# A change to a kernel

A Trainium2 kernel in raw Bass. Each change is traced through the code before it is run; then its result is given, and at the end why.

## The inputs

From the reference program:

~~~python
D_MODEL = 1024
BATCH = 1
SEQ = 512
DEPTH = 1
HEAD_DIM = 64
MIX_WIDTH = D_MODEL
N_GROUPS = 4
GROUP_WIDTH = MIX_WIDTH // N_GROUPS
HEADS_PER_GROUP = GROUP_WIDTH // HEAD_DIM
FOX_HEADS = HEADS_PER_GROUP
MOBA_HEADS = HEADS_PER_GROUP
SB_HEADS = HEADS_PER_GROUP
SWA_HEADS = HEADS_PER_GROUP
SWA_KV_HEADS = SWA_HEADS // 2
SWA_KV_WIDTH = SWA_KV_HEADS * HEAD_DIM
QUERY_BLOCK = 128
MOBA_BLOCK = 256
MOBA_TOPK = 3
MOBA_QUERY_CHUNK = 32
SWA_WINDOW = 128
NUM_BUCKETS = 32
REL_MAX_DISTANCE = 1024
RMS_EPS = 1e-6
FORGET_BIAS_INIT = 2.0
NEG_INF = -1e30
ATTN_SCALE = HEAD_DIM ** -0.5
SPLIT_SIZES = (
    GROUP_WIDTH, GROUP_WIDTH, GROUP_WIDTH, FOX_HEADS, GROUP_WIDTH,
    GROUP_WIDTH, GROUP_WIDTH, GROUP_WIDTH, GROUP_WIDTH,
    GROUP_WIDTH, GROUP_WIDTH, GROUP_WIDTH, GROUP_WIDTH,
    GROUP_WIDTH, SWA_KV_WIDTH, SWA_KV_WIDTH, GROUP_WIDTH,
)
IN_WIDTH = sum(SPLIT_SIZES)
N_NSA_HEADS = 8
N_KV_HEADS = 2
GQA_GROUP = N_NSA_HEADS // N_KV_HEADS
N_BRANCHES = 3
def setup_inputs(seed=0):
    out = dict(first_inputs(seed))
    for name, value in second_inputs(seed + 1).items():
        if name != "x":
            out[name + "_2"] = value
    return out
def setup_inputs(seed=0):
    import zlib
    import numpy as np
    out = dict(_drawn_inputs(seed))
    spreads = {}
    factors = {'norm_gain': 5.256,
     'b_forget': 5.201,
     'fox_qk_gain': 8.0,
     'moba_qk_gain': 8.0,
     'swa_qk_gain': 8.0,
     'sinks': 64.0,
     'rel_bias': 6.99,
     'cmp_pos_k_2': 64.0,
     'gmlp_ln_b_2': 200.0,
     'rel_bias_2': 39.853,
     'norm_mix_pre_2': 8.0,
     'norm_mix_post_2': 21.85,
     'norm_ffn_pre_2': 8.0,
     'norm_ffn_post_2': 25.487,
     'cmp_w1_k_2': 8.0,
     'cmp_w2_k_2': 8.0,
     'cmp_pos_v_2': 8.0,
     'cmp_w1_v_2': 7.229,
     'cmp_w2_v_2': 4.146,
     'gmlp_ln_g_2': 64.0,
     'gmlp_b_s_2': 53.232}
    for name, (base, spread) in spreads.items():
        noise = np.random.default_rng([zlib.crc32(name.encode()), seed]).standard_normal(out[name].shape)
        drawn = base * np.exp(spread * noise) if base else spread * noise
        out[name] = jnp.asarray(drawn.astype(out[name].dtype))
    for name, factor in factors.items():
        out[name] = (out[name] * factor).astype(out[name].dtype)
    return out
~~~

## The kernel

This version passes the check below. Parts that the changes do not touch are left out, as marked.

~~~python
from contextlib import ExitStack
import numpy as np
import concourse.bass as bass
from concourse import mybir
F32 = mybir.dt.float32
F32R = mybir.dt.float32r
BF16 = mybir.dt.bfloat16
ALU = mybir.AluOpType
ACT = mybir.ActivationFunctionType
AX = mybir.AxisListType
P = 128
SEQ = 512
D = 1024
NT = SEQ // P
KD = D // P
HD = 64
EPS = 1e-6
LN_EPS = 1e-5
MASK = -1e30
FLOOR = -1e29
QSCALE = HD ** -0.5
FF = 2816
NCMP = 31
RING = 6
SPINS = (3, 5, 3)
X_ORDER = (0, 2, 1, 3)
FQ, FV, FG = 0, 512, 772
MQ, MV, MG = 1028, 1540, 1796
SQ_, SV, SG_ = 2052, 2564, 2820
WQ, WG = 3076, 3588
CHUNKS1 = [
    [(FQ, 512)],
    [(FV, 260)],
    [(MQ, 512)],
    [(MV, 256), (SV, 256)],
    [(SQ_, 512)],
    [(WQ, 512)],
    [(FG, 256), (MG, 256)],
    [(SG_, 256), (WG, 256)],
]
CHUNKS2 = [[(512, 384), (1280, 24)], [(0, 512)], [(896, 384)], [(1816, 512)], [(1304, 512)]]
W_OUT = [[(0, 512)], [(512, 512)]]
GU_CHUNKS = FF // 256
PLAIN = 2
OPS = ("A11", "S1", "S2", "S3", "A12", "A22", "S4")
UNITS = (0, 1, 2, 3, 0, 4, 1)
OP_SLOTS = 4
LO_BY_DVE = (1, 3)
N_OPS = len(OPS) * (GU_CHUNKS - PLAIN)
DOWN_TILES = FF // P
HALVES = {"out2": (1, 0)}
BY_ROWS = {("out2", 1): 3, ("down", DOWN_TILES - 1): 2}
TOKEN_AT = (0, 1, 3, 2)
TOKEN_IN = (0, 1, 2, 0)
FULL = [[(3, 0, 4)], [(2, 0, 3), (0, 0, 1)], [(1, 0, 2)]]
BAND = [[(1, 0, 2), (2, 1, 2)], [(3, 2, 2), (0, 0, 1)]]
KEYS = [[0], [1, 3], [2]]
KEY_COLS = {0: 0, 1: 512, 3: 896, 2: 1024}
def rel_bucket_of(dist, max_distance):
    half = 16
    d = np.maximum(dist, 0)
    ratio = np.log(np.maximum(d, half).astype(np.float32) / np.float32(half)).astype(np.float32)
    large = half + (ratio / np.float32(np.log(max_distance / half)) * np.float32(half)).astype(np.int32)
    return np.where(d < half, d, np.minimum(large, 31))
def one_hot(dist, valid, max_distance):
    out = np.zeros((33, len(dist)), np.float32)
    b = rel_bucket_of(dist, max_distance)
    out[b[valid], np.nonzero(valid)[0]] = 1.0
    out[32, ~valid] = MASK
    return out
def constants():
    i = np.arange(P)
    tri = (i[:, None] <= i[None, :]).astype(np.float32)
    d_full = 511 - np.arange(640)
    d_band = 255 - np.arange(384)
    b, j = np.divmod(np.arange(1024), 64)
    d_cmp = 16 * (29 - j) + b + 1
    return {
        "ident": np.eye(P, dtype=np.float32),
        "tri_ones": np.concatenate([tri, np.ones((P, 384), np.float32)], 1),
        "suffix": np.ascontiguousarray(tri.T),
        "causal": np.where(i[None, :] > i[:, None], np.float32(-MASK), np.float32(0)),
        "strict": np.where(i[:, None] >= i[None, :], np.float32(MASK), np.float32(0)),
        "hot_full": one_hot(d_full, d_full >= 0, 1024),
        "hot_band": one_hot(d_band, (d_band >= 0) & (d_band < 128), 1024),
        "hot_t5": one_hot(d_full, d_full >= 0, 128),
        "hot_cmp": one_hot(d_cmp, d_cmp >= 0, 128),
    }
def slots_and_groups():
    groups, first = [], {}
    s = 0
    for phase, chunks in (("in1", CHUNKS1), ("out1", W_OUT), ("in2", CHUNKS2), ("out2", W_OUT)):
# ... lines 93 to 110 left out
def halves(phase):
    return HALVES.get(phase, (0, 1))
def k_tile(phase, n):
    return 4 * halves(phase)[n // 4] + n % 4
HEAD_COUNT = {"fox": 4, "moba": 4, "swa": 4, "slc": 8, "win": 8}
# ... lines 116 to 196 left out
LAGGED = {("S", "qt"): 0, ("T", "S"): 1, ("O", "T"): 2, ("qt", "qb"): 3, ("F", "sp_b"): 4, ("OS", "F"): 5, ("CS", "cmpkv"): 6,
# ... lines 198 to 201 left out
PLAN = {'lags': (3, 2, 3, 0, 3, 2, 0, 3, 2, 0, 1, 0, 2, 5, 0, 8, 0, 4, 3, 1, 0, 0, 2, 0, 1, 0, 1), 'norm_fox': (42, 11, 7, 5), 'logf': 63, 'C': (84, 4), 'fox': (83, 8, 3, 7, 10), 'norm_moba': (104, 8, 3, 21), 'moba': (130, 7, 6, 4, 11), 'qt_sb': (162, 3), 'sb': (174, 11, 3, 8, 12, 18, 3, 29), 'norm_swa': (196, 6, 4, 11), 'swa': (232, 5, 1, 5, 10), 'gates1': (234, 260), 'gx_out1': (237, -13), 'xt_out1': (256, 0), 'out1': (69,), 'qt_cmp': (41, 4), 'gates2': 38, 'blocks': 55, 'hidden': (64, 65, 67, 69), 'hid_t': (67, 72), 'cmpkv': 70, 'qt_q': (63, 2), 'qt_slc': (67, 4), 'qt_win': (105, 6), 'cmp': (77, 3, 3, 5, 6), 'slc': (88, 6, 2, 6, 10), 'win': (136, 6, 2, 6, 10), 'gelu': (135, 158), 'gm_a': (138, 4), 'gm_b': (146, 5), 'gm_w': (144, 13), 'gm': (162, 6), 'xt_out2': (182, 1), 'out2': (46, 43, 51, 45), 'pow_fox': (0, 1, 0, 0), 'pow_moba': (0, 0, 0, 0), 'pow_swa': (0, 2, 0, 2)}
def make_timeline(first, n_slots):
    tl = []
    def hi_lo(s):
        if s + 4 < n_slots and (s + 4 < first["down", 0] or s >= first["down", 0]):
            tl.append(("split", s + 4))
    def mm(phase, c, n, per=1):
        for j in range(per):
            hi_lo(first[phase, c] + n * per + j)
        tl.append(("mm", phase, c, n))
    def quarter(phase, c, n, t):
        if t == 0:
            mm(phase, c, n)
        else:
            tl.append(("mq", phase, c, n, t))
# ... lines 217 to 222 left out
    before, held, given = {}, [], {}
    def order(step):
        return 0.5 if step[:2] == ("qt", "cmp") else rank[step[0]]
    def on(q, *steps):
        before.setdefault(q, []).extend(steps)
    def softmax_head(q, name, h, plan, pace, lag_t, lag_o):
        for g in range(len(plan)):
            on(q + pace * g, ("S", name, h, g))
            on(q + pace * g + lag_t, ("T", name, h, g))
            on(q + pace * g + lag_o, ("O", name, h, g))
    def heads(name, plan, start, period, pace, lag_t, lag_o):
        for h in range(HEAD_COUNT[name]):
            softmax_head(start + period * h, name, h, plan, pace, lag_t, lag_o)
    for name in ("fox", "moba", "swa"):
        start, step, lag_b, lag_q = PLAN["norm_" + name]
# ... lines 238 to 262 left out
    def flush(q, product=None):
        def ready(step):
            for other in follows(step):
                if other not in given:
                    return False
                pair = (step[0], other[0])
                if pair in LAGGED and q < given[other] + PLAN["lags"][LAGGED[pair]]:
                    return False
            return True
        held.extend(sorted(before.pop(q, []), key=order))
        moved = True
        while moved:
# ... lines 275 to 299 left out
    def out_product(phase, after, begun):
        hf = halves(phase)[1]
        for c in range(2):
            for n in range(KD):
                if c == 0 and n == begun and after:
                    tl.extend(("gx", phase, t, hf) for t in range(2))
                if (phase, c) == ("out2", 1) and n >= 4:
                    tl.extend([("mm", phase, c, n)] if n < KD - 1 else [])
                    if n == 4:
                        tl.extend(("split", first["gu", 0] + j) for j in range(3))
                elif c or n >= begun:
                    mm(phase, c, n)
# ... lines 312 to 318 left out
                if c == 1 and after:
                    if n == 3:
                        tl.extend(("gx", after, t, 0) for t in range(NT))
                    for t in {4: (0,), 5: (1, 2), 6: (3,)}.get(n, ()):
                        tl.append(("xt", after, t, 0))
            if phase == "out1" or c == 0:
                tl.append(("ev", phase, c))
            if phase == "out2" and c == 0:
                tl.append(("gains",))
                tl.extend(("sqa", t) for t in range(NT))
    tl.extend([("zero", "fox"), ("spin", 0), ("gain_cols",), ("spin", 1)])
    tl.extend(("xp", "in1", t, 0) for t in X_ORDER)
    tl.extend([("spin", 2), ("split", 0), ("xt", "in1", 0, 0), ("xt", "in1", 1, 0), ("split", 1)])
    tl.extend([("xt", "in1", 2, 0), ("xt", "in1", 3, 0), ("split", 2), ("split", 3)])
    for c in range(len(CHUNKS1)):
        for k in range(KD):
            for t in range(NT):
                flush(4 * (8 * c + k) + t, ("in1", c, k))
            if (c, k) == (0, 2):
                tl.extend(("xp", "in1", t, 1) for t in X_ORDER)
                tl.extend(("xt", "in1", q, 1) for q in range(4))
            if (c, k) == (0, 3):
                tl.extend(("sq", "in1", t) for t in range(NT))
                tl.append(("ms", "in1", 0))
            if (c, k) == (0, 4):
                tl.append(("hots",))
            if (c, k) == (0, 6):
                tl.extend([("rows",), ("rows_out",)])
            if (c, k) == (0, 7):
                tl.append(("zero", "moba"))
            if (c, k) == (1, 2):
                tl.extend([("cmp_rows",), ("cmp_rows_out",)])
    rest(256, "out1", PLAN["out1"])
    out_product("out1", "in2", len(PLAN["out1"]))
# ... lines 353 to 363 left out
    start, step, lag_t, lag_b, lag_o = PLAN["cmp"]
# ... lines 365 to 374 left out
        start, step = PLAN[name]
# ... lines 376 to 379 left out
    for c in range(len(CHUNKS2)):
        for k in range(KD):
            if c == 0 and k == 0:
                tl.extend([("gx", "in2", 0, 1), ("gx", "in2", 1, 1)])
            for t in range(NT):
                flush(4 * (8 * c + k) + t, ("in2", c, k))
            if c == 0 and k < 3:
                for t in ((0,), (1,), (2, 3))[k]:
                    tl.append(("xt", "in2", t, 1))
                    if t < 2:
                        tl.append(("gx", "in2", t + 2, 1))
                if k == 2:
                    for t in range(NT):
                        tl.append(("sq", "in2", t))
                    tl.append(("ms", "in2", 0))
    rest(160, "out2", PLAN["out2"])
    out_product("out2", None, len(PLAN["out2"]))
    def finish(t):
        return [("sq", "mix", t), ("ms", "mix", t), ("yg", t)]
    row = [("mm", "out2", 1, KD - 1)] + [("mq", "out2", 1, KD - 1, t) for t in range(1, NT)]
    tl.extend([row[0]] + finish(0))
    tl.extend([row[1], ("gx", "gu", 0, 0)] + finish(1) + [("ycopy", 0)])
    tl.extend([row[2], ("gx", "gu", 1, 0)] + finish(2) + [("xt", "gu", 0, 0), ("xt", "gu", 1, 0), ("ycopy", 1)])
    tl.extend([row[3], ("gx", "gu", 2, 0)] + finish(3) + [("ycopy", 2), ("gx", "gu", 3, 0)])
    tl.extend([("mh", "gu", 0, 0, 0), ("xt", "gu", 2, 0), ("ycopy", 3)])
    tl.extend([("mh", "gu", 0, 1, 0), ("xt", "gu", 3, 0), ("split", first["gu", 0] + 3), ("mh", "gu", 0, 2, 0)])
    tl.append(("gx", "gu", 0, 1))
    for n in range(3):
        hi_lo(first["gu", 0] + n)
        tl.append(("mh", "gu", 0, n, 1))
        for t in ((0,), (1,), (2, 3))[n]:
            if t + 1 < NT:
                tl.append(("gx", "gu", t + 1, 1))
            tl.append(("xt", "gu", t, 1))
    def forms(n):
        if n < N_OPS and OPS[n % 7][0] == "S":
            tl.append(("form", n))
    for c in range(PLAIN):
        for k in range(0 if c else 3, KD):
            mm("gu", c, k)
            if c == 0 and 2 < k < 7:
                tl.extend([("res", k - 3), ("sq", "gu", k - 3)])
            if c == 0 and k == 6:
                tl.append(("ms", "gu"))
            if c == 0 and k == 7:
                tl.extend([("token", 0), ("token", 1)])
            if c == 1 and k < 2:
                tl.append(("token", 2 + k))
            if c == 1 and k == 3:
                tl.append(("ev", "gu", 0))
                forms(1)
                tl.append(("operand", 0))
            if c == 1 and k == 5:
                forms(2)
                tl.append(("operand", 1))
            if c == 1 and k == 6:
                forms(3)
                tl.append(("operand", 2))
        if c:
            tl.append(("ev", "gu", c))
    for n in range(N_OPS):
        c, q = PLAIN + n // 7, n % 7
        forms(n + 4)
        if n + 3 < N_OPS:
            tl.append(("operand", n + 3))
        tl.append(("seventh", n))
        if q == 0 and c > PLAIN:
            tl.append(("second", c - 1))
        if q == 1:
            if c > PLAIN:
                tl.append(("ev", "gu", c - 1))
            tl.append(("keep", c))
        if q == 3:
            tl.append(("sum2", c))
        if q == 4:
            tl.append(("sum3", c))
        if q == 5:
            tl.append(("first", c))
        if q == 6:
            tl.append(("first_act", c))
        if n >= N_OPS - 4:
            tl.append(("act", n - (N_OPS - 4)))
        if n == N_OPS - 1:
            tl.extend(("split", first["down", 0] + j) for j in range(4))
    tl.extend([("second", GU_CHUNKS - 1), ("ev", "gu", GU_CHUNKS - 1)])
    for kt in range(DOWN_TILES):
        if 4 <= kt + 2 < DOWN_TILES:
            tl.append(("act", kt + 2))
        mm("down", kt, 0, 2)
    for t in range(NT):
        tl.extend([("sq", "ffn", t), ("yf", t, 0), ("ms", "ffn", t), ("yf", t, 1), ("post", "ffn", t)])
    tl.insert(tl.index(("qa", "swa", 0)), ("zero", "swa"))
    return tl
def hybrid_two_block_kernel(nc, a, c, out):
    groups, first, n_slots = slots_and_groups()
    timeline = make_timeline(first, n_slots)
    nth, seen = {}, {}
    def kind(step):
        k = step[0]
        if k == "hidden" and step[2]:
            return "hidden_b"
        return {"S": "sc", "Z": "sc", "C": "sc", "CS": "sc", "hidden": "sc", "gm": "sc", "cmpkv": "sc",
                "T": "tr", "F": "tr", "CT": "tr", "hid_t": "tr", "qt": "tr", "gm_w": "tr",
                "OS": "o", "O": "o", "CO": "o", "qa": "ms", "gm_a": "ms"}.get(k, k)
    for step in timeline:
# ... lines 485 to 487 left out
    with ExitStack() as ctx:
        def sem(name):
            return ctx.enter_context(nc.semaphore(name))
        BASE = 16512
        raw_half = [n_part if phase != "down" else chunk % 2 for phase, chunk, n_part, _, _ in groups]
        def at(name, kb, shape, dtype=F32):
            return nc.alloc_sbuf_tensor_at(name, [P] + shape, dtype, offset=BASE + int(kb * 1024))
        XT = at("XT", 0, [KD, 2, SEQ], F32R)
        WR = at("WR", 32, [RING, 2, 512], F32R)
        RAW = at("RAW", 56, [2, 4, 512])
# ... lines 498 to 508 left out
        ONES_AT = 117.75 + 456 / 256
        V_AT = int((139 - ONES_AT) * 256)
# ... lines 511 to 562 left out
        GG = at("GG", 159, [D])
        XG = at("XG", 175, [NT, D])
        YG = at("YG", 191, [NT, D])
# ... lines 566 to 569 left out
        TT = at("TT", 168, [4, 4, 2, 256], F32R)
        AT = TT.rearrange("p i k x n -> p (i k x n)").rearrange("p (j x n) -> p j x n", j=8, x=2)
        RAW_B = at("RAW_B", 72, [2, 4, 512])
        formed = [at("formed0", 200, [4, 256]), at("formed1", 104, [4, 256]), at("formed2", 108, [4, 256])]
        gain_ffn = at("gain_ffn", 113.75, [D])
        half = st[:, 0:4]
# ... lines 576 to 604 left out
        psum = ctx.enter_context(nc.psum_tensor("psum", [P, 8, 512], F32))
        MM = [psum[:, i, :] for i in range(4)]
        SC = [psum[:, 4, :], psum[:, 5, :]]
        TR = psum[:, 6, :]
        OB = psum[:, 7, :]
        XB = [psum[:, 4 + i, :] for i in range(4)]
        SET = [[psum[:, i, :] for i in (4, 5, 0, 1)], [psum[:, i, :] for i in (6, 7, 2, 3)]]
        def unit_bank(c, u):
            return (5 * (c - PLAIN) + u) % 8
        last_units = [unit_bank(GU_CHUNKS - 1, u) for u in range(5)]
        others = [b for b in range(8) if b not in last_units]
        DOWN_BANKS = [[last_units[u] for u in (3, 0, 4, 1)], others + [last_units[2]]]
        DOWN = [[psum[:, b, :] for b in row] for row in DOWN_BANKS]
        def raw_block(c, name):
            raw = RAW_B if (c - PLAIN) % 2 == 0 else RAW
            return raw[:, int(name[2]) - 1, :, 256 * (int(name[1]) - 1):256 * int(name[1])]
        WS = WR.rearrange("p s x n -> p (s x n)").rearrange("p (q k x n) -> p q k x n", q=3, k=4, x=2)
        def operand(n):
            q = (n + 1) % OP_SLOTS
            return XT[:, 0:4, :, 256:512] if q == 3 else WS[:, q, :, :, :]
        def token_block(q):
            if q in (0, 4, 6):
                lo = 0 if q == 0 else 4
                return XT[:, lo:lo + 4, :, 256 if q == 6 else 0:512 if q == 6 else 256]
            return TT[:, {1: 0, 2: 1, 3: 2, 5: 3}[q], :, :, :]
        form_index = {n: sum(OPS[m % 7][0] == "S" for m in range(n)) for n in range(N_OPS)}
        lo_index = {n: sum(((m % 7) in LO_BY_DVE) == ((n % 7) in LO_BY_DVE) for m in range(n)) for n in range(N_OPS)}
        def source(n):
            c, name = PLAIN + n // 7, OPS[n % 7]
            return raw_block(c, name) if name[0] == "A" else formed[form_index[n] % 3][:, :, :]
        def wait_lo(eng, n):
            eng.wait_ge(lo_dve if (n % 7) in LO_BY_DVE else lo_pool, lo_index[n] + 1)
        def wait_raw_used(eng, c):
            eng.wait_ge(formed_done, form_index[7 * (c - PLAIN) + 6] + 1)
            for q in (0, 4, 5):
                wait_lo(eng, 7 * (c - PLAIN) + q)
        rows_d = nc.dram_tensor("rows_scratch", [20, 640], F32, kind="Internal").ap()
        rep_d = nc.dram_tensor("rep_scratch", [20, P, 640], F32, kind="Internal").ap()
        cmp_d = nc.dram_tensor("cmp_scratch", [8, 8, 1025], F32, kind="Internal").ap()
        r_d = nc.dram_tensor("r_scratch", [1, SEQ], F32, kind="Internal").ap()
        repb_d = nc.dram_tensor("repb_scratch", [4, P, 384], F32, kind="Internal").ap()
# ... lines 646 to 666 left out
        v_chain = sem("dve_chain")
# ... lines 668 to 730 left out
        formed_done = sem("weight_sums_formed")
        token_done = sem("token_sums_formed")
        token_hi = sem("token_sums_hi")
        token_lo = sem("token_sums_lo")
# ... lines 735 to 740 left out
        def group_cols(phase, chunk):
            return {"in1": CHUNKS1, "out1": W_OUT, "in2": CHUNKS2, "out2": W_OUT}[phase][chunk]
        weights = {"in1": a["w_in"], "out1": a["w_out"], "in2": a["w_in_2"], "out2": a["w_out_2"],
                   "gu": a["w_gate_up_2"], "down": a["w_down_2"]}
        def evac_engine(phase, chunk, t):
            if phase == "out1":
                return "dve"
            return "act" if t % 2 == 0 else "dve"
        ev_count = {}
        n_act = n_dve = 0
        for step in timeline:
# ... lines 752 to 761 left out
        def wait_evacuated(eng, step, t=NT - 1):
            later = [evac_engine(step[1], step[2], u) for u in range(t + 1, NT)]
            for who, count, done in (("act", ev_act, ev_count[step][0]), ("dve", ev_dve, ev_count[step][1])):
                if done - later.count(who) > 0:
                    eng.wait_ge(count, done - later.count(who))
        HEADS = {"fox": (FULL, 4), "moba": (FULL, 4), "swa": (BAND, 4), "slc": (FULL, 8), "win": (FULL, 8)}
        def prev_head(name, h):
            if h:
                return (name, h - 1)
            return {"fox": None, "moba": ("fox", 3), "swa": ("sb", 3), "slc": ("cmp", 3), "win": ("slc", 7)}[name]
        def last_o(head):
            name, h = head
            if name == "sb":
                return ("OS", h)
            if name == "cmp":
                return ("CO", h)
            return ("O", name, h, len(HEADS[name][0]) - 1)
        def head_index(name, h):
            return {"fox": 0, "moba": 4, "swa": 12, "slc": 0, "win": 8}[name] + h
        def segments(plan, g):
            col = 0
            n = sum(len(x) for x in plan[:g])
            for i, j, m in plan[g]:
                yield i, j, m, col, n
                col += m * P
                n += 1
        def width(plan, g):
            return P * sum(m for _, _, m in plan[g])
        GROUP_AT = [0, 512, 1024]
        KINDS1 = {"fox": 0, "moba": 1, "sb": 2, "swa": 3}
        def q_of(name, h):
            if name in KINDS1:
                return QK1[name][:, h, :]
            return qS[:, h, :]
        def k_of(name, h, x=0):
            if name in KINDS1:
                return QK1[name][:, 4 + h // 2, :]
            return kS[0 if name == "slc" else 1][:, x, h // 4, :]
        def v_of(name, h, j):
            if name in ("slc", "win"):
                return V2[:, j, 0 if name == "slc" else 1, :], h // 4
            if name == "swa":
                return V1[:, j, 768:896], h // 2
            lo = 256 * KINDS1[name] + P * (h // 2)
            return V1[:, j, lo:lo + P], h % 2
        def ones_and_v(name, h, j):
            words = V_AT
            if name in ("slc", "win"):
                at_ = words + 2 * P * j + (0 if name == "slc" else P) + HD * (h // 4)
            elif name == "swa":
                at_ = words + 896 * j + 768 + HD * (h // 2)
            else:
                at_ = words + 896 * j + 256 * KINDS1[name] + HD * h
            return ones_up[:, 0:2 * at_].rearrange("p (x n) -> p x n", x=2)[:, :, 0:HD]
        def bias_of(name, h, i, m):
            if name == "fox":
                return fox_c[:, h, 0:m * P]
            if name == "moba":
                return bias_moba[:, h, 384 - P * i:512]
            if name == "swa":
                return bias_swa[:, h, 256 - m * P:256]
            return bias_t5[:, h, 384 - P * i:512]
        def q_ready(name):
            return {"slc": ("qt", "q", 3), "win": ("qt", "win", 3)}.get(name, ("qt", name, 3))
        high_index = {}
        for step in timeline:
# ... lines 828 to 830 left out
        for step in timeline:
# ... lines 832 to 835 left out
            def copy(o, i):
                if phase == "out2":
                    return eng.activation(o, i, ACT.Copy) if act_ else eng.tensor_copy(o, i)
                r = rr[:, t:t + 1]
                return eng.activation(o, i, ACT.Copy, scale=r) if act_ else eng.tensor_scalar(o, i, r, None, ALU.mult)
# ... lines 841 to 879 left out
        def wait_bank(eng, phase, ch, t):
            if t < NT - 1:
                eng.wait_ge(bank_full, (NT - 1) * chunk_ends.index(("mm", phase, ch, KD - 1)) + t + 1)
            else:
                eng.wait_ge(w_used, first[phase, ch] + KD)
        def by_dve(step):
            return step[3] == 0
        def take_transposed(eng, step):
            _, name, h, g = step
            w = width(HEADS[name][0], g)
            eng.wait_ge(tr_in, nth[step] + 1)
            prev = prev_head(name, h)
            if prev is not None:
                same = prev[0] in HEADS and HEADS[prev[0]][0] is HEADS[name][0]
                eng.wait_ge(o_in, nth[("O", *prev, g) if same else last_o(prev)] + 1)
            dst, src = probT[:, GROUP_AT[g]:GROUP_AT[g] + w], TR[:, 0:w]
            (eng.activation(dst, src, ACT.Copy) if eng is nc.scalar else eng.tensor_copy(dst, src)).then_inc(tr_out, 1)
        def xt_bank(step):
            _, phase, t, hf = step
            if (phase, hf) in (("out1", 0), ("out2", 1)):
                return ("mm", t)
            return ("xb", 2 + t % 2 if phase == "gu" else t % 2 if phase == "in2" else t)
        xt_before, by_bank = {}, {}
        for step in timeline:
# ... lines 904 to 906 left out
        def wait_rows(eng, phase, hf, count):
            eng.wait_ge(count, nth["xt", phase, 3, hf] + 1)
        o_heads = {}
        n_heads = 0
        for step in timeline:
# ... lines 912 to 917 left out
        def _(sp):
            def bcast(dst, src, n):
                return sp.dma_start(dst, src.rearrange("o n -> o n").broadcast_to([P, n]))
            x_v = a["x"].rearrange("o (t p) d -> p (o t) d", p=P)
            raw_count = [0, 0]
            def load_group(g):
# ... lines 924 to 942 left out
                W = weights[phase]
# ... lines 944 to 961 left out
            def load_tables():
                sp.dma_start(tab1[0:32, :], a["rel_bias"]).then_inc(s_tab, 16)
                sp.dma_start(tab2[0:32, :], a["rel_bias_2"]).then_inc(s_tab, 16)
                for name, lo, n in (("hot_full", 0, 640), ("hot_band", 640, 384), ("hot_t5", 1024, 640)):
                    sp.dma_start(hots[0:33, lo:lo + n], c[name]).then_inc(s_tab, 16)
            def small_loads():
                sp.dma_start(tri_raw[:, 0:512], c["tri_ones"]).then_inc(s_const, 16)
                sp.dma_start(tri_raw[:, 512:640], c["suffix"]).then_inc(s_const, 16)
                sp.dma_start(stage[:, 0:128], c["causal"]).then_inc(s_const, 16)
                sp.dma_start(stage[:, 128:256], c["strict"]).then_inc(s_const, 16)
                with nc.allow_non_contiguous_dma(reason="gains as columns: a few hundred words, once"):
                    for n, name in enumerate(("fox_qk_gain", "moba_qk_gain", "swa_qk_gain")):
                        for e in range(2):
                            sp.dma_start(qk_gain[64 * e:64 * e + 64, 2 * n:2 * n + 2],
                                         a[name].rearrange("o j d -> d (o j)")).then_inc(s_const, 16)
                bcast(b_forget, a["b_forget"], 4).then_inc(s_const, 16)
                bcast(minus_sinks, a["sinks"], 4).then_inc(s_const, 16)
            def store_rows():
                sp.wait_ge(tab_out, 4)
                sp.dma_start(rows_d[0:4, 0:640], rows[0:4, 0:640]).then_inc(s_rows, 16)
                sp.dma_start(rows_d[4:8, 0:384], rows[4:8, 640:1024]).then_inc(s_rows, 16)
                sp.dma_start(rows_d[8:16, 0:640], rows[0:8, 1024:1664]).then_inc(s_rows, 16)
            def replicate_full(lo):
                for h in range(lo, lo + 4):
                    sp.dma_start(rep_d[h], rows_d[h:h + 1, :].broadcast_to([P, 640])).then_inc(s_rep, 16)
            def replicate_moba():
                sp.wait_ge(s_rows, 48)
                replicate_full(0)
            def replicate_band():
                for h in range(4):
                    sp.dma_start(repb_d[h], rows_d[4 + h:5 + h, 0:384].broadcast_to([P, 384])).then_inc(s_rep, 16)
            def skewed(dst, rep, h, n, pitch):
                return sp.dma_start(dst, bass.AP(rep.tensor, h * P * pitch + P - 1, [[pitch - 1, P], [1, n]]))
            def load_bias_moba():
                sp.wait_ge(s_rep, 16 * 4)
                for h in range(4):
                    skewed(bias_moba[:, h, :], rep_d, h, 512, 640).then_inc(s_bias1, 16)
            def load_bias_swa():
                sp.wait_ge(s_rep, 16 * 8)
                for h in range(4):
                    skewed(bias_swa[:, h, :], repb_d, h, 256, 384).then_inc(s_bias1, 16)
            def load_bias2():
                sp.wait_ge(sc_in, nth["hidden", 1, 0] + 1)
                for h in range(8):
                    skewed(bias_t5[:, h, :], rep_d, 8 + h, 512, 640).then_inc(s_bias2, 16)
            def load_hot_cmp():
                sp.dma_start(hot_cmp[0:33, :], c["hot_cmp"]).then_inc(s_cmp, 16)
            def store_cmp_rows():
                sp.wait_ge(cmp_out, 2)
                for q in range(8):
                    sp.dma_start(cmp_d[:, q, 0:1024], cmp_rows[0:8, :]).then_inc(s_cmp_rows, 16)
            def load_cmp_bias():
                sp.wait_ge(s_cmp_rows, 16 * 8)
                for i in range(NT):
                    src = bass.AP(cmp_d.tensor, 31 - 8 * i, [[64, P], [8 * 1025, 8], [1, 32]])
                    sp.dma_start(cmp_bias[:, i, :, :], src).then_inc(s_cmp_bias, 16)
            def load_x_again():
                sp.wait_ge(sc_in, nth["S", "swa", 3, 1] + 1)
                sp.dma_start(x_again[:, :, :], x_v).then_inc(s_xa, 16)
            def load_w1(kv):
                if kv:
                    sp.wait_ge(tr_in, nth["F", 3, 2] + 1)
                    sp.wait_ge(sp_done, 4)
                else:
                    wait_evacuated(sp, ("ev", "out1", 1))
                src = a[("cmp_w1_k_2", "cmp_w1_v_2")[kv]]
                sp.dma_start(w1[kv][:, :, :], src.rearrange("o (m p) f -> p (o m) f", p=P)).then_inc(s_w1[kv], 16)
            def load_small2():
                for e in range(2):
                    sp.dma_start(w2k[:, :, 64 * e:64 * e + 64],
                                 a["cmp_w2_k_2"].rearrange("o (f p) d -> p (o f) d", p=P)).then_inc(s_small2, 16)
                sp.dma_start(w2v[:, :, :], a["cmp_w2_v_2"].rearrange("o (f p) d -> p (o f) d", p=P)).then_inc(s_small2, 16)
                with nc.allow_non_contiguous_dma(reason="position rows as columns, once"):
                    for n, name in enumerate(("cmp_pos_k_2", "cmp_pos_v_2")):
                        v = a[name].rearrange("o (m e) d -> e d (o m)", e=2)
                        for e in range(2):
                            sp.dma_start(pos[64 * e:64 * e + 64, 16 * n:16 * n + 16], v[e]).then_inc(s_small2, 16)
                    sp.dma_start(gmlp_b, a["gmlp_b_s_2"].rearrange("o g t -> t (o g)")).then_inc(s_small2, 16)
            def load_gmlp():
                sp.wait_ge(o_out, o_heads["CO", 3])
                sp.wait_ge(tr_in, nth["qt", "win", 3] + 1)
                sp.dma_start(ws_nat[:, :, :], a["gmlp_w_s_2"].rearrange("o g t s -> t (o g) s")).then_inc(s_gm_in, 16)
                bcast(ln_g[:, :], a["gmlp_ln_g_2"], 512).then_inc(s_gm_in, 16)
                bcast(ln_b[:, :], a["gmlp_ln_b_2"], 512).then_inc(s_gm_in, 16)
            def store_r():
                sp.wait_ge(r_ready, nth["ms", "gu"] + 1)
                sp.dma_start(r_d.rearrange("o (p t) -> p (o t)", t=NT), rr_x).then_inc(r_stored, 16)
            def spread_r():
                sp.wait_ge(gx_done, nth["gx", "gu", 3, 1] + 1)
                sp.wait_ge(r_stored, 16)
                sp.dma_start(r_raw[:, :], r_d.broadcast_to([P, SEQ])).then_inc(rbc_done, 16)
            def load_gain(n, name, pre):
                if pre is not None:
                    sp.wait_ge(pre[0], pre[1])
                bcast((gain + [gain_ffn])[n][:, :], a[name], D).then_inc(s_gain, 16)
# ... lines 1057 to 1075 left out
            def load_x(t, hf):
                cols = slice(512 * hf, 512 * hf + 512)
                sp.dma_start(R1[:, t, cols], x_v[:, t, cols]).then_inc(s_x[t][hf], 16)
# ... lines 1079 to 1102 left out
            def product(outp, stationary, moving, start, stop):
                for n, (x, y) in enumerate(((0, 0), (0, 1), (1, 0))):
                    last = pe.matmul(outp, stationary(x), moving(y), start=start and n == 0, stop=stop and n == 2)
                return last
            def distance_rows():
                pe.wait_ge(hots_rounded, 1)
                for n, (bank, table) in enumerate(((SC[0], tab1_parts), (SC[1], tab1_parts), (TR, tab_parts), (OB, tab_parts))):
                    lo, hi = (0, 512, 1024, 1536, 1664)[n:n + 2]
                    for x in range(2):
                        last = pe.matmul(bank[0:8, 0:hi - lo], table[0:33, 8 * x:8 * x + 8], hots_r[0:33, lo:hi],
                                         start=x == 0, stop=x == 1)
                    last.then_inc(tab_done, 1)
            def wait_tr(step):
                if nth[step]:
                    pe.wait_ge(tr_out, nth[step])
                else:
                    pe.wait_ge(tab_out, 3)
            def wait_tile_evacuated(prev, t):
                who = evac_engine(prev[1], prev[2], t)
                done = ev_count[prev][0 if who == "act" else 1]
                mine = [u for u in range(NT) if evac_engine(prev[1], prev[2], u) == who]
                pe.wait_ge(ev_act if who == "act" else ev_dve, done - len(mine) + mine.index(t) + 1)
            def wait_sc(step):
                if nth[step] >= 2:
                    pe.wait_ge(sc_out, nth[step] - 1)
            def wait_bank_read(bank, before):
                for m in reversed(range(before)):
                    c, u = PLAIN + m // 7, UNITS[m % 7]
                    if unit_bank(c, u) == bank:
                        pe.wait_ge(unit_read, 5 * (c - PLAIN) + {2: 1, 3: 2, 0: 3, 4: 4, 1: 5}[u])
                        return
                wait_evacuated(pe, ("ev", "gu", 0 if bank in (4, 5, 0, 1) else 1))
# ... lines 1135 to 1207 left out
                        wait_tile_evacuated(("ev", "in1", 7), t)
                    elif (phase, hf) == ("out2", 1):
                        wait_tile_evacuated(("ev", "in2", 4), t)
# ... lines 1211 to 1520 left out
                elif what == "gm":
                    u = step[1]
                    wait_sc(step)
                    pe.wait_ge(gm_n, NT)
                    pe.wait_ge(tr_out, nth["gm_w", 1] + 1)
                    for q in range(2):
                        g = 2 * u + q
                        last = pe.matmul(SC[nth[step] % 2][:, 256 * q:256 * q + 256], wsT[:, g, :],
                                         zv[:, :, HD * g:HD * g + HD], start=True, stop=True)
                    last.then_inc(sc_in, 1)
        @block.scalar
        def _(act):
            x_rows = a["x"].rearrange("o (t p) d -> p (o t) d", p=P)
            act.dma_start(ident[:, :], c["ident"]).then_inc(s_ident, 16)
            for t in (2, 3):
                act.dma_start(R1[:, t, 0:512], x_rows[:, t, 0:512]).then_inc(s_x[t][0], 16)
            link_n = [0]
            def link(ins):
                link_n[0] += 1
                ins.then_inc(a_chain, 1)
                act.wait_ge(a_chain, link_n[0])
            raw_seen = [0, 0]
            group_of = {}
            for g, (phase, chunk, part, s0, w) in enumerate(groups):
                if phase == "seven":
                    continue
                n = 1 if phase == "down" else (2 if phase == "gu" else len(group_cols(phase, chunk)))
                raw_seen[raw_half[g]] += 16 * n
                for q in range(4):
                    group_of[s0 + q] = (g, q, w, raw_seen[raw_half[g]])
            for step in timeline:
                what = step[0]
                if what == "split":
                    s = step[1]
                    g, q, w, landed = group_of[s]
                    if s < 2:
                        act.wait_ge(s_first[s], 16)
                    else:
                        act.wait_ge(s_raw[raw_half[g]], landed)
                    if first["down", 0] <= s < first["down", 0] + RING:
                        act.wait_ge(sevenths, max(n for n in range(N_OPS) if (n + 1) % OP_SLOTS == s % RING // 2) + 1)
                    elif s >= RING:
                        act.wait_ge(w_used, s - RING + 1)
                    act.activation(WR[:, s % RING, 0, 0:w], RAW[:, raw_half[g], q, 0:w], ACT.Copy).then_inc(w_hi, 1)
                elif what == "token":
                    i = step[1]
                    act.wait_ge(token_done, i + 1)
                    if i == 0:
                        act.wait_ge(xt_lo, nth["xt", "gu", 3, 1] + 1)
                    act.activation(TT[:, TOKEN_AT[i], :, 0, :], formed[TOKEN_IN[i]][:, :, :], ACT.Copy).then_inc(token_hi, 1)
                elif what == "operand":
                    n = step[1]
                    ch, q = PLAIN + n // 7, n % 7
                    if OPS[q][0] == "A":
                        act.wait_ge(s_seven[ch % 2], 64 * ((ch - PLAIN) // 2 + 1))
                    else:
                        act.wait_ge(formed_done, form_index[n] + 1)
                    if n >= OP_SLOTS:
                        act.wait_ge(sevenths, n - OP_SLOTS + 1)
                    else:
                        at_ = (n + 1) % OP_SLOTS
                        used = [s_ for s_ in range(first["gu", 0], first["gu", 1] + KD) if s_ % RING // 2 == at_]
                        act.wait_ge(w_used, max(used) + 1 if at_ < 3 else first["gu", 1] + 4)
                        if at_ == 3:
                            act.wait_ge(token_done, 4)
                    act.activation(operand(n)[:, :, 0, :], source(n), ACT.Copy).then_inc(op_hi, 1)
                elif what == "keep":
                    ch = step[1]
                    act.wait_ge(sevenths, 7 * (ch - PLAIN) + 1)
                    act.wait_ge(ev_dve, ev_count["ev", "gu", ch - 1][1])
                    act.activation(gated[:, 0, :], psum[:, unit_bank(ch, 0), :], ACT.Copy).then_inc(kept, 1)
                elif what in ("first", "second"):
                    ch, half_ = step[1], int(what == "second")
                    act.wait_ge(gate_scaled, 2 * ch + half_ + 1)
                    act.activation(gated[:, 1 - half_, :], gated[:, 1 - half_, :], ACT.Silu).then_inc(gs_done, 1)
                elif what == "gain_cols":
                    act.wait_ge(gain_cols, 1)
                    act.activation(gain[0][:, 0:KD], MM[1][:, 0:KD], ACT.Copy).then_inc(gain_copied, 1)
                elif what == "xt" and step[1] == "in1":
                    _, _, q, hf = step
                    act.wait_ge(xt_in, nth[step] + 1)
                    if (q, hf) == (0, 0):
                        act.wait_ge(gain_copied, 1)
                    act.activation(XT[:, 4 * hf + q, 0, :], XB[q], ACT.Copy, scale=gain[0][:, 4 * hf + q:4 * hf + q + 1]).then_inc(xt_hi, 1)
                elif what == "xt":
                    _, phase, t, hf = step
                    act.wait_ge(xt_in, nth[step] + 1)
                    if (phase, hf) == ("gu", 0):
                        wait_bank(act, "out2", 1, t)
# ... lines 1610 to 1771 left out
        def _(dve):
            link_n = [0]
            def link(ins):
                link_n[0] += 1
                ins.then_inc(v_chain, 1)
                dve.wait_ge(v_chain, link_n[0])
# ... lines 1778 to 1796 left out
            for step in timeline:
# ... lines 1798 to 1972 left out
                elif what == "qt":
# ... lines 1974 to 1976 left out
                    if name in KINDS1:
# ... lines 1978 to 1985 left out
                        parts = [(slice(0, 64), by_head[0:64, :, 0, :], 0), (slice(64, 128), by_head[64:128, :, 1, :], 0),
                                 (slice(0, 128), QK1[name][:, 4:6, tok], 1)]
                        for own, to, part in parts:
                            if name == "sb":
                                last = dve.tensor_scalar(to, q_k[own, part], QSCALE if part == 0 else 1.0, None, ALU.mult)
                            else:
                                gcol = 2 * {"fox": 0, "moba": 1, "swa": 2}[name] + part
                                last = dve.tensor_scalar(to, q_k[own, part], qk_gain[own, gcol:gcol + 1], None, ALU.mult)
                    elif name == "q":
                        dve.wait_ge(high_done, high_index[step])
# ... lines 1996 to 2204 left out
                    i = step[1]
                    dve.wait_ge(o_in, nth[step] + 1)
                    if i == 0:
                        dve.wait_ge(sc_in, nth["hidden", 1, 0] + 1)
                    dve.tensor_tensor(R1[:, i, 0:512].rearrange("p (h d) -> p h d", h=8), OB.rearrange("p (h d) -> p h d", h=8),
                                      cf8[:, 8 * i:8 * i + 8].unsqueeze(2).broadcast_to([P, 8, HD]), ALU.mult).then_inc(o_out, 1)
                elif what == "gm_w":
                    u = step[1]
                    dve.wait_ge(tr_in, nth[step] + 1)
                    dve.tensor_tensor(wsT[:, 4 * u:4 * u + 4, :], TR.rearrange("p (q n) -> p q n", q=4),
                                      tri[:, 0:P].bitcast(F32).unsqueeze(1).broadcast_to([P, 4, P]), ALU.mult).then_inc(tr_out, 1)
                elif what == "gm_a":
                    t = step[1]
                    dve.wait_ge(gelu_done, t + 1)
                    z = zv[:, t, :]
                    link(dve.tensor_reduce(negmu[:, t:t + 1], z, AX.X, ALU.add))
                    link(dve.tensor_scalar(negmu[:, t:t + 1], negmu[:, t:t + 1], 1.0 / 512, None, ALU.mult))
                    link(dve.tensor_scalar(z, z, negmu[:, t:t + 1], None, ALU.subtract))
                    link(dve.tensor_tensor_reduce(sq[:, :], z, z, 1.0, 0.0, ALU.mult, ALU.add, ss_g[:, t:t + 1]))
                    dve.tensor_scalar(ss_g[:, t:t + 1], ss_g[:, t:t + 1], 1.0 / 512, LN_EPS, ALU.mult, ALU.add).then_inc(ms_ready, 1)
                elif what == "gm_b":
                    t = step[1]
                    z = zv[:, t, :]
                    dve.wait_ge(r_ready, nth["gm_a", t] + 1)
                    dve.wait_ge(s_gm_in, 48)
                    link(dve.scalar_tensor_tensor(out=z, in0=z, scalar=rr_g[:, t:t + 1], in1=ln_g[:, :], op0=ALU.mult, op1=ALU.mult))
                    dve.tensor_tensor(z, z, ln_b[:, :], ALU.add).then_inc(gm_n, 1)
                elif what == "gm":
                    u = step[1]
                    dve.wait_ge(sc_in, nth[step] + 1)
                    dve.wait_ge(gelu_done, 2 * NT)
                    for q in range(2):
                        g = 2 * u + q
                        dst = R1[:, :, 512 + HD * g:512 + HD * g + HD]
                        last = dve.scalar_tensor_tensor(out=dst, in0=SC[nth[step] % 2][:, 256 * q:256 * q + 256].rearrange("p (n d) -> p n d", n=4),
                                                        scalar=gmlp_b[:, g:g + 1], in1=dst, op0=ALU.add, op1=ALU.mult)
                    last.then_inc(sc_out, 1)
                elif what == "act":
                    kt = step[1]
                    dve.wait_ge(act_hi, kt + 1)
                    dve.tensor_tensor(AT[:, kt % 8, 1, :], actT[:, kt, :], AT[:, kt % 8, 0, :].bitcast(F32), ALU.subtract).then_inc(act_lo, 1)
                elif what == "token":
                    i = step[1]
                    to = formed[TOKEN_IN[i]][:, :, :]
                    def x_block(k_half, t_half, part):
                        return XT[:, 4 * k_half:4 * k_half + 4, part, 256 * t_half:256 * t_half + 256].bitcast(F32)
                    if i in (0, 3):
                        if i == 3:
                            dve.wait_ge(token_lo, 3)
                        k_late, k_early = (0, 0) if i == 0 else (1, 0)
                        t_early = 0 if i == 0 else 1
                        other = formed[1][:, :, :]
                        link(dve.tensor_tensor(to, x_block(k_late, 1, 0), x_block(k_early, t_early, 0), ALU.subtract))
                        link(dve.tensor_tensor(other, x_block(k_late, 1, 1), x_block(k_early, t_early, 1), ALU.subtract))
                        dve.tensor_tensor(to, to, other, ALU.add).then_inc(token_done, 1)
                    elif i == 1:
                        link(dve.tensor_tensor(to, x_block(1, 1, 0), formed[0][:, :, :], ALU.subtract))
                        dve.tensor_tensor(to, to, x_block(1, 1, 1), ALU.add).then_inc(token_done, 1)
                    else:
                        link(dve.tensor_tensor(to, formed[1][:, :, :], x_block(1, 0, 0), ALU.subtract))
                        dve.tensor_tensor(to, to, x_block(1, 0, 1), ALU.subtract).then_inc(token_done, 1)
                    dve.wait_ge(token_done, i + 1)
                    dve.wait_ge(token_hi, i + 1)
                    dve.tensor_tensor(TT[:, TOKEN_AT[i], :, 1, :], to, TT[:, TOKEN_AT[i], :, 0, :].bitcast(F32), ALU.subtract).then_inc(token_lo, 1)
                elif what == "form":
                    n = step[1]
                    c, name = PLAIN + n // 7, OPS[n % 7]
                    m = form_index[n]
                    to = source(n)
                    if name == "S1":
                        dve.wait_ge(s_seven[c % 2], 64 * ((c - PLAIN) // 2 + 1))
                    if m >= 3:
                        wait_lo(dve, [o for o in range(n) if form_index[o] == m - 3 and OPS[o % 7][0] == "S"][0])
                        dve.wait_ge(formed_done, m)
                    else:
                        dve.wait_ge(token_lo, 4)
                    if name == "S1":
                        ins = dve.tensor_tensor(to, raw_block(c, "A21"), raw_block(c, "A22"), ALU.add)
                    elif name == "S2":
                        dve.wait_ge(formed_done, m)
                        ins = dve.tensor_tensor(to, source(n - 1), raw_block(c, "A11"), ALU.subtract)
                    elif name == "S3":
                        ins = dve.tensor_tensor(to, raw_block(c, "A11"), raw_block(c, "A21"), ALU.subtract)
                    else:
                        dve.wait_ge(formed_done, m - 1)
                        ins = dve.tensor_tensor(to, raw_block(c, "A12"), source(n - 4), ALU.subtract)
                    ins.then_inc(formed_done, 1)
                elif what == "operand" and step[1] % 7 in LO_BY_DVE:
                    n = step[1]
                    dve.wait_ge(op_hi, n + 1)
                    w = operand(n)
                    dve.tensor_tensor(w[:, :, 1, :], source(n), w[:, :, 0, :].bitcast(F32), ALU.subtract).then_inc(lo_dve, 1)
                elif what == "sum2":
                    c = step[1]
                    dve.wait_ge(sevenths, 7 * (c - PLAIN) + 3)
                    dve.wait_ge(kept, c - PLAIN + 1)
                    dve.tensor_tensor(gated[:, 0, :], psum[:, unit_bank(c, 2), :], gated[:, 0, :], ALU.add).then_inc(unit_read, 1)
                elif what == "sum3":
                    c = step[1]
                    n0 = 7 * (c - PLAIN)
                    u3 = actT[:, 2 * c:2 * c + 2, 0:256]
                    c22 = actT[:, 2 * c:2 * c + 2, 256:512]
                    if c == PLAIN:
                        dve.wait_ge(sq_done, nth["sq", "gu", 3] + 1)
                    dve.wait_ge(sevenths, n0 + 4)
                    dve.wait_ge(unit_read, 5 * (c - PLAIN) + 1)
# ... lines 2311 to 2350 left out
        def _(pool):
# ... lines 2352 to 2363 left out
            for step in order:
# ... lines 2365 to 2374 left out
                if what == "operand":
                    n = step[1]
                    if n % 7 in LO_BY_DVE:
                        continue
                    pool.wait_ge(op_hi, n + 1)
# ... lines 2380 to 2407 left out
_INS = [
# ... lines 2409 to 2413 left out
def kernel(**inputs):
# ... lines 2415 to 2418 left out
    for name in _INS:
        v = np.ascontiguousarray(inputs[name])
        arrays[f"in_{name}_dram"] = v
        args[name] = nc.dram_tensor(f"in_{name}_dram", v.shape, mybir.dt.from_np(v.dtype), kind="ExternalInput").ap()
    for name, v in constants().items():
        arrays[f"const_{name}_dram"] = v
        consts[name] = nc.dram_tensor(f"const_{name}_dram", v.shape, mybir.dt.from_np(v.dtype), kind="ExternalInput").ap()
    out = nc.dram_tensor("out_0_dram", (1, SEQ, D), F32, kind="ExternalOutput").ap()
# ... lines 2427 to 2430 left out
~~~

## The check

Each version is built for the chip and then run in the instruction-level simulator with its race detector on. The run must end, and the outputs must be finite and agree with the reference within bounds. A version can fail by a data race, a semaphore race, a deadlock, NaN or inf, wrong values, a read of memory that it has not written, or a refusal by the build. The simulator fills memory that was never written with NaN and refuses most reads of bytes that still belong to an earlier tile. The race detector takes semaphore waits and drains, with what follows from them, as order. Queue order serves between TensorE's matmuls and transposes, except in the row-tile case below; on another engine it does not order a compute instruction's write after an earlier compute instruction's read, whatever the distance. It also counts as data races, when nothing orders them, two engines on one PSUM bank and 32-partition quadrant, reads included; two matmuls from different row tiles of one tiling mode into one bank and quadrant; and two Pool instructions in which different Q7 cores both read or both write the same 16 partitions, the cores being counted from each operand's start partition. A wait on an engine's compute instruction covers its earlier compute instructions. Most reads of SBUF or PSUM bytes last written under another tensor's name are refused, padding included.

## Change 1, to the kernel above

~~~diff
--- before.py
+++ after.py
@@ -45,7 +45,7 @@
 OPS = ("A11", "S1", "S2", "S3", "A12", "A22", "S4")
 UNITS = (0, 1, 2, 3, 0, 4, 1)
 OP_SLOTS = 4
-LO_BY_DVE = (1, 3)
+LO_BY_DVE = (0, 1, 2, 3, 5, 6)
 N_OPS = len(OPS) * (GU_CHUNKS - PLAIN)
 DOWN_TILES = FF // P
 HALVES = {"out2": (1, 0)}
@@ -422,17 +422,19 @@
             if c == 0 and k == 6:
                 tl.append(("ms", "gu"))
             if c == 0 and k == 7:
-                tl.extend([("token", 0), ("token", 1)])
-            if c == 1 and k < 2:
-                tl.append(("token", 2 + k))
+                tl.extend([("token", 0), ("token", 1), ("token", 2)])
+            if c == 1 and k == 1:
+                tl.append(("token_split", 0))
+            if c == 1 and k == 2:
+                tl.extend([("token_split", 1), ("token_split", 2), ("token", 3)])
             if c == 1 and k == 3:
-                tl.append(("ev", "gu", 0))
+                tl.extend([("ev", "gu", 0), ("token_split", 3)])
                 forms(1)
                 tl.append(("operand", 0))
-            if c == 1 and k == 5:
+            if c == 1 and k == 4:
                 forms(2)
                 tl.append(("operand", 1))
-            if c == 1 and k == 6:
+            if c == 1 and k == 5:
                 forms(3)
                 tl.append(("operand", 2))
         if c:
@@ -1562,7 +1564,7 @@
                     elif s >= RING:
                         act.wait_ge(w_used, s - RING + 1)
                     act.activation(WR[:, s % RING, 0, 0:w], RAW[:, raw_half[g], q, 0:w], ACT.Copy).then_inc(w_hi, 1)
-                elif what == "token":
+                elif what == "token_split":
                     i = step[1]
                     act.wait_ge(token_done, i + 1)
                     if i == 0:
@@ -2263,6 +2265,9 @@
                     else:
                         link(dve.tensor_tensor(to, formed[1][:, :, :], x_block(1, 0, 0), ALU.subtract))
                         dve.tensor_tensor(to, to, x_block(1, 0, 1), ALU.subtract).then_inc(token_done, 1)
+                elif what == "token_split":
+                    i = step[1]
+                    to = formed[TOKEN_IN[i]][:, :, :]
                     dve.wait_ge(token_done, i + 1)
                     dve.wait_ge(token_hi, i + 1)
                     dve.tensor_tensor(TT[:, TOKEN_AT[i], :, 1, :], to, TT[:, TOKEN_AT[i], :, 0, :].bitcast(F32), ALU.subtract).then_inc(token_lo, 1)
~~~

### Trace

1. The diff, hunk by hunk.
- `LO_BY_DVE` grows from `(1, 3)` to `(0, 1, 2, 3, 5, 6)`: the low half of the seventh-product operands moves from Pool to DVE except q = 4. Touches `operand(n)`, `lo_dve`, `lo_pool`, `lo_index`.
- Timeline: tokens 0, 1 and 2 all come at (c, k) = (0, 7). Token 3 comes at (1, 2). New `token_split` steps come at (1, 1), (1, 2) and (1, 3). Operands 1 and 2 come one k earlier.
- ACT: the high-part copy into `TT` now runs at `token_split`.
- DVE: the waits on `token_done` and `token_hi`, and the low-part subtract, move out of `token` into `token_split`. Touches `formed[0..2]`, `TT`, `token_done`, `token_hi`, `token_lo`.

2. Pool and DVE share of the low halves.
Does each producer match its waiter? `lo_index[n]` counts earlier m of the same class. For n = 0..6 the DVE class gives 0, 1, 2, 3, -, 4, 5; q = 4 gives Pool index 0. For n = 7 the DVE index is 6, and for n = 11 the Pool index is 1. At the last chunk (c = 10, n = 56..62), n = 62 has DVE index 6·8 + 5 = 53, so its wait is for 54, the total of 6·9. DVE runs `step[1] % 7 in LO_BY_DVE` and Pool skips the same set with `continue`, so every operand has exactly one producer. `wait_lo` picks its semaphore by the same test.

3. Can DVE now wait on itself?
In `form`, m >= 3 waits for the low half of the operand whose formed index is m - 3. Form 6 (m = 3) is issued at n = 2 and needs operand 1, issued before the loop. Form 8 (m = 4) at n = 4 needs operand 2, already issued. Form 10 (m = 6) at n = 6 needs operand 6, issued at n = 3. Every target is earlier in DVE's stream.
The low part of operand n + 3 waits for `op_hi` at n + 4, and ACT's copy there waits for `sevenths` at n, that is, products 0..n-1. Those lie earlier in the timeline. On banks, unit 3 of a chunk reuses the previous chunk's unit 0 and unit 4 its unit 1; the reads of both come before that point. The printed lines give no cycle here.

4. Legality of the moved subtracts.
Operands are `source(n)` in SBUF and `w[:, :, 0, :].bitcast(F32)`, starting at partition 0, with an F32R output. This is the same form that q = 1 and 3 already had on DVE. The start quadrants agree, so the cross-quadrant hazard does not arise.

5. Deadlock among the split steps.
DVE order is token 0, 1, 2, split 0, split 1, split 2, token 3, split 3. Token 3 waits `token_lo` at 3, met by splits 0 to 2 before it. ACT's split i waits `token_done` at i + 1: 1, 2 and 3 come from tokens already issued, and 4 from token 3, which does not depend on ACT's split 3. ACT's operand 2 has slot (2 + 1) % 4 = 3 and waits `token_done` at 4; it follows split 3 on ACT. No cycle.

6. Lifetime of the formed buffers across the splits.
`TOKEN_IN` is (0, 1, 2, 0). Token 3 overwrites `formed[0]` and `formed[1]` (its `other`). The readers are ACT's copies and DVE's subtracts of splits 0 and 1. `dve.wait_ge(token_lo, 3)` covers these, and each low subtract itself waited on `token_hi`. The later write to `formed[0]` is thus ordered. Token 2 moves earlier into `formed[2]`; the earlier owner of 108 KiB lies in lines left out, so nothing is concluded there.

7. What the moved waits used to order between consecutive tokens.
Previously token 0 ended with `dve.wait_ge(token_done, i + 1)`, then `token_hi`, then the low part. That put a completed wait between token 0's last sum and token 1. Now the stream for i = 0 is
`link(tensor_tensor(to, ...))` writing `formed[0]`,
`link(tensor_tensor(other, ...))` writing `formed[1]`,
`dve.tensor_tensor(to, to, other, ALU.add).then_inc(token_done, 1)`, which reads `formed[0]` and `formed[1]` and writes `formed[0]`. This last one is not linked.

8. Token 1 follows at once in the timeline: `tl.extend([("token", 0), ("token", 1), ("token", 2)])`.
Is there any wait before its first instruction? The `i == 1` branch starts with `link(dve.tensor_tensor(to, x_block(1, 1, 0), formed[0][:, :, :], ALU.subtract))`, with no `wait_ge` in front. It reads `formed[0]`, which the preceding instruction is still writing, and writes `formed[1]`, which that instruction is still reading. The `link` wait comes after this instruction and cannot order it against its predecessor. The two link waits of token 0 cover only token 0's first two instructions.
The Trainium skill's Vector engine page says that the drain between DVE instructions does not make a same-engine read-after-write safe without a semaphore. The checker also does not take DVE queue order for a write after an earlier read, and `formed[1]` is exactly that. Both pairs are unordered.

9. Token 1 to token 2.
Token 1's last instruction, `dve.tensor_tensor(to, to, x_block(1, 1, 1), ALU.add)`, writes `formed[1]` and is not linked. Token 2's first instruction reads `formed[1]` with no wait before it. This is another unordered pair. Token 2's unlinked last sum into `formed[2]` is safe, because split 2 waits `token_done` at 3.

10. Weighing.
The counts, the slots and the cycles close. The pairs of steps 8 and 9 are present on every schedule, since the DVE stream is fixed and the printed token branch holds no other wait. Wrong values might follow on silicon, but the race detector would meet the unordered accesses to `formed[0]` and `formed[1]` first. The forecast is a data race at token 1.

Verdict before the run: it fails with a data race (chance of passing: 4 in 100).

### Result

The version failed with a data race.

~~~text
RaceCondition: Single-core race (core 0)
READ(formed0_124) without proper synchronization with prior op WRITE(formed0_124) which is DVE instruction #857, but this READ is only synchronized with DVE instructions through #856.
Prior Instruction I-9938 : DVE TensorTensor wait:S[dve_chain]>=153 out=[dt.float32@formed0_124_set:[[1024, 128], [1, 1024]]] in=[dt.float32@formed0_124_set:[[1024, 128], [1, 1024]], dt.float32@formed1_125_set:[[1024, 128], [1, 1024]]] op=AluOpType.add  update:S[token_sums_formed]++1
Current Instruction I-9939 : DVE TensorTensor out=[dt.float32@formed1_125_set:[[1024, 128], [1, 1024]]] in=[dt.float32@XT_49_set+4352:[[8192, 128], [1024, 4], [1, 256]], dt.float32@formed0_124_set:[[1024, 128], [1, 1024]]] op=AluOpType.subtract  update:S[dve_chain]++1
~~~

## Trying a fix

Step 8 of the trace found it. I-9938, wait `dve_chain` >= 153, is token 0's unlinked sum into `formed0`, #857; I-9939 is token 1's first subtract, ordered only through #856. Token 2 needs the same wait on `token_done`, and token 1 also gets a wait on `xt_lo`, an order it had through `token_hi`.

~~~diff
--- before.py
+++ after.py
@@ -2249,4 +2249,8 @@
                     i = step[1]
                     to = formed[TOKEN_IN[i]][:, :, :]
+                    if i in (1, 2):
+                        dve.wait_ge(token_done, i)
+                    if i == 1:
+                        dve.wait_ge(xt_lo, nth["xt", "gu", 3, 1] + 1)
                     def x_block(k_half, t_half, part):
                         return XT[:, 4 * k_half:4 * k_half + 4, part, 256 * t_half:256 * t_half + 256].bitcast(F32)
~~~

The waits at 1 and 2 count the last sums of tokens 0 and 1, so both uses of `formed[0]` and `formed[1]` are ordered. Token 3 keeps `token_lo` at 3. The `xt_lo` wait covers the second half of `XT` and was already implied before the change, so a deadlock is unlikely. What remains is the earlier write to `formed[2]`, whose previous owner is in left-out lines, and the enlarged DVE share of low halves. Chance of passing: 85 in 100.

The patched version passed the check.

The pass confirms that the two `token_done` waits remove the reported race and leave no other that the check finds; the patched version was not run on a chip. Every moved step of the change is kept. The `xt_lo` wait was tested only together with them. The message did not ask for it. Whether it is needed rests on left-out writers of the low half of `XT`, and the pass does not tell.

## Why change 1 failed

On VectorE a read of bytes that the preceding instruction writes needs a wait that covers that write, or an explicit drain. The checker applies this, and the Trainium skill's Vector engine page agrees. Before the change, `dve.wait_ge(token_done, i + 1)` followed each token's last sum and stood ahead of the next one's first read. The page measured stale data for a tail read and a `[P, 1]` scalar, not for a reader that walks 1024 words in the writer's order, so harm on a chip is unclear.

The trace in hindsight. Step 8 decided it, on the unlinked sum and the moved wait that step 7 had identified.

Step 6's list of readers leaves out token 1, which reads `formed[0]`, and token 2, which reads `formed[1]`; the `token_lo` wait before token 3 covers both as well. The recounts hold, among them DVE index 53 and the wait for 54 at n = 62, form 10 needing operand 6, and ACT's operand copy waiting for `sevenths` at n.

Step 8's second pair, the write of `formed[1]` after token 0's sum reads it, and step 9's pair between tokens 1 and 2 were not reported by the run. The patched version has neither: its `token_done` waits are 1 for token 1 and 2 for token 2.

Its pass also settles, for the simulator, the cycles examined in steps 3 and 5, and the earlier write of `formed[2]` that step 6 left open. Step 3's bank remark leaned partly on left-out evacuation lines.

To carry over. When a wait is moved out of a repeated step on an engine other than TensorE, check whether it also ordered one step's last unlinked instruction before the next step reads or overwrites what that instruction writes, or overwrites what it reads.
